# A change to a kernel

A Trainium2 kernel in Tile. Each change is traced through the code before it is run; then its result is given, and at the end why.

## The inputs

From the reference program:

~~~python
D_MODEL = 1024
BATCH = 1
SEQ = 512
DEPTH = 1
CHUNK = 64
N_HEADS_A = 4
HEAD_DIM_A = 64
WIDTH_A = N_HEADS_A * 2 * HEAD_DIM_A
Q_BLOCK = 128
N_HEADS_B = 8
HEAD_DIM_B = 64
WIDTH_B = N_HEADS_B * HEAD_DIM_B
N_PREV_CHUNKS = 8
REL_CLIP = 128
IN_COLS = 3 * WIDTH_A + 3 * WIDTH_B + 2 * D_MODEL
N_EXPERTS = 32
TOP_K = 4
D_FF = 1024
SWIGLU_ALPHA = 1.702
SWIGLU_LIMIT = 7.0
EXPERT_BLOCK = 128
DEEPNORM_ALPHA = (2 * DEPTH) ** 0.25
DEEPNORM_BETA = (8 * DEPTH) ** -0.25
LN_EPS = 1e-5
HEAD_DIM = D_MODEL // 16
NSA_HEADS = 6
NSA_KV_GROUPS = 2
NSA_HPG = NSA_HEADS // NSA_KV_GROUPS
CMP_BLOCK = 32
CMP_STRIDE = 16
CMP_HIDDEN = 2 * HEAD_DIM
SLC_BLOCK = 64
SLC_TOPN = 16
WINDOW = 512
NSA_QBLOCK = 64
FORCE_BONUS = 1000.0
NEG_BIG = -1e30
LB_FLOOR = 1e-30
SB_HEADS = 4
SB_QBLOCK = 128
HG_HEADS = 6
HG_KDIM = HEAD_DIM
HG_VDIM = HEAD_DIM
HG_CHUNK = 64
NUM_BUCKETS = 32
MAX_DISTANCE = 128
D_NSA = NSA_HEADS * HEAD_DIM
D_KV = NSA_KV_GROUPS * HEAD_DIM
D_SB = SB_HEADS * HEAD_DIM
def setup_inputs(seed=0):
    out = dict(first_inputs(seed))
    for name, value in second_inputs(seed + 1).items():
        if name != "x":
            out[name + "_2"] = value
    return out
def setup_inputs(seed=0):
    import zlib
    import numpy as np
    out = dict(_drawn_inputs(seed))
    spreads = {}
    factors = {'b_gate': 8.0,
     'lambda_q1': 24.477,
     'lambda_k1': 3.869,
     'lambda_q2': 4.906,
     'lambda_k2': 6.718,
     'subln_w': 5.452,
     'rel_bias': 8.0,
     'w_branch_b': 3.459,
     'b_router': 8.0,
     'b_exp_in': 8.0,
     'b_exp_out': 8.0,
     'cmp_pos_2': 8.0,
     'w_ck1_2': 5.547,
     'w_ck2_2': 5.529,
     'hg_norm_w_2': 5.943,
     'rel_bias_2': 5.089,
     'ln_b_2': 2.667}
    for name, (base, spread) in spreads.items():
        noise = np.random.default_rng([zlib.crc32(name.encode()), seed]).standard_normal(out[name].shape)
        drawn = base * np.exp(spread * noise) if base else spread * noise
        out[name] = jnp.asarray(drawn.astype(out[name].dtype))
    for name, factor in factors.items():
        out[name] = (out[name] * factor).astype(out[name].dtype)
    return out
~~~

## The kernel

This version passes the check below. Parts that the changes do not touch are left out, as marked.

~~~python
from contextlib import ExitStack
import numpy as np
import concourse.bacc as bacc
import concourse.bass as bass
import concourse.mybir as mybir
import concourse.tile as tile
from concourse._compat import with_exitstack
from concourse.bass_utils import run_bass_kernel_spmd
F32 = mybir.dt.float32
FR = mybir.dt.float32r
BF = mybir.dt.bfloat16
I32 = mybir.dt.int32
U32 = mybir.dt.uint32
AF = mybir.ActivationFunctionType
OP = mybir.AluOpType
AX = mybir.AxisListType
NEG = -1.0e30
ALPHA = 2.0 ** 0.25
NS, NH = 17, 10
LL = 4, 2
CE = 20
LP = 1
HF, SF = 104, 85
GX = 12
OL, OS, OL2, OS2, OE = 1, 1, 3, 1, 26
PK = (0, 2)
GMAX = 7.0 * (1.0 + float(np.tanh(7.0 * 0.851)))
def f(ap):
    return ap.bitcast(F32)
def mix_in(main, fill, nm, nf):
    i = j = 0
    for _ in main:
        i += 1
        while j * nm < i * nf:
            j += 1
            if next(fill, 1):
                break
    for _ in fill:
        pass
class K:
    def __init__(self, tc, ctx, a, out, dbg):
        self.tc, self.nc, self.a, self.out, self.dbg = tc, tc.nc, a, out, dbg
        E = ctx.enter_context
        self.const = E(tc.tile_pool(name="const", bufs=1))
        self.S = E(tc.tile_pool(name="S", bufs=NS))
        self.W = E(tc.tile_pool(name="W", bufs=2))
        self.P = E(tc.tile_pool(name="P", bufs=2, space=bass.MemoryType.PSUM))
        self.D = E(tc.tile_pool(name="D", bufs=1, space=bass.MemoryType.DRAM))
        self.n = 0
        self.ws_init()
    def uid(self, s):
        self.n += 1
        return f"{s}_{self.n}"
    def slot(self, shape, dt=FR, name="s"):
        small = int(np.prod(shape[1:])) <= 1024
        return self.S.tile(shape, dt, name=self.uid(name), tag="H" if small else "S", bufs=NH if small else NS)
    def ps(self, shape, tag, bufs):
        return self.P.tile(shape, F32, name=self.uid(tag), tag=tag, bufs=bufs)
    def mm(self, shape=(128, 512)):
        return self.ps(list(shape), "mm", 4)
    def tp(self, shape=(128, 4, 128)):
        return self.ps(list(shape), "tp", 2)
    def sc(self, shape=(128, 512)):
        return self.ps(list(shape), "sc", 2)
    def w(self, shape, dt, tag, bufs=2):
        return self.W.tile(shape, dt, name=self.uid(tag), tag=tag, bufs=bufs)
    def mm3(self, out, l, r, start, stop, **kw):
        (lh, ll), (rh, rl) = l, r
        mm = self.nc.tensor.matmul
        mm(out, lh, rh, start=start, stop=False, **kw)
        mm(out, lh, rl, start=False, stop=False, **kw)
        mm(out, ll, rh, start=False, stop=stop, **kw)
    def mm3s(self, ops, start, stop):
        for x, y in ((0, 0), (0, 1), (1, 0)):
            for out, l, r in ops:
                self.nc.tensor.matmul(out, l[x], r[y], start=start and x == y, stop=stop and x == 1)
    def split(self, src, hi, lo, scale=1.0):
        nc = self.nc
        nc.scalar.activation(hi, src, AF.Copy, scale=scale)
        if scale == 1.0:
            nc.vector.tensor_tensor(lo, src, f(hi), op=OP.subtract)
        else:
            nc.vector.scalar_tensor_tensor(lo, src, scale, f(hi), op0=OP.mult, op1=OP.subtract)
    def ws_init(self):
        self.plan, self.raws, self.ready = [], [], []
        self.ws_ld = self.ws_sp = self.ws_used = 0
        self.look_l, self.look_s = 2, 1
        self.ws_cap = 1 << 30
    def ws_add(self, shape, *pieces):
        self.plan.append((shape, pieces))
    def ws_cols(self, w, c0, n):
        w3 = w.rearrange("(k p) c -> p k c", p=128)[:, :, c0:c0 + n]
        self.ws_add([128, w3.shape[1], n], (lambda r: r, w3))
    def ws_pump(self, nl, ns):
        nl = min(nl, self.ws_cap, len(self.plan))
        while self.ws_ld < nl:
            shape, pieces = self.plan[self.ws_ld]
            raw = self.slot(shape, F32, "raw")
            for sel, src in pieces:
                self.nc.sync.dma_start(sel(raw), src)
            self.raws.append(raw)
            self.ws_ld += 1
        while self.ws_sp < min(ns, self.ws_ld):
            shape, _ = self.plan[self.ws_sp]
            raw = self.raws[self.ws_sp]
            hi = self.slot(shape, FR, "whi")
            lo = self.slot(shape, FR, "wlo")
            self.split(raw, hi, lo)
            self.raws[self.ws_sp] = None
            self.ready.append((hi, lo))
            self.ws_sp += 1
    def ws_get(self):
        i = self.ws_used
        self.ws_used += 1
        self.ws_pump(i + 1 + self.look_s + self.look_l, i + 1 + self.look_s)
        r = self.ready[i]
        self.ready[i] = None
        return r
    def gb(self, g, b):
        t = self.slot([128, 2, 1024], F32, "gb")
        for i, n in enumerate((g, b)):
            ap = self.a[n]
            self.nc.sync.dma_start(t[:, i, :], bass.AP(tensor=ap.tensor, offset=ap.offset, ap=[[0, 128], [1, 1024]]))
        return t[:, 0, :], t[:, 1, :]
    def consts(self):
        nc, c = self.nc, self.const
        t = self.w([128, 512], I32, "s")
        nc.gpsimd.iota(t[:, :128], pattern=[[1, 128]], base=0, channel_multiplier=-1)
        self.ident = c.tile([128, 128], F32, name="ident")
        nc.vector.tensor_scalar(self.ident, t[:, :128], 0.0, None, op0=OP.is_equal)
        self.ones = c.tile([128, 128], F32, name="ones")
        nc.vector.memset(self.ones, 1.0)
        self.eps = c.tile([128, 1], F32, name="eps")
        nc.vector.memset(self.eps, 1e-5)
        self.mhalf = c.tile([128, 8], F32, name="mhalf")
        nc.vector.memset(self.mhalf, -0.5)
    def dists(self):
        nc = self.nc
        self.dist = self.slot([128, 512], F32, "dist")
        t2 = self.w([128, 512], I32, "s")
        nc.gpsimd.iota(t2, pattern=[[1, 512]], base=-384, channel_multiplier=-1)
        nc.scalar.activation(self.dist, t2, AF.Abs)
# ... lines 143 to 158 left out
    def transp(self, src, i, hi, lo):
        nc = self.nc
        for g in range(2):
            tp = self.tp()
            for k in range(4):
                nc.tensor.transpose(tp[:, k, :], src[:, (4 * g + k) * 128:(4 * g + k + 1) * 128], self.ident)
            self.split(tp, hi[g][:, :, i * 128:(i + 1) * 128], lo[g][:, :, i * 128:(i + 1) * 128])
    def block1(self):
# ... lines 167 to 177 left out
        def gate_cols(n):
            jj, t, x = n // 4, n // 2 % 2, n % 2
            self.ws_cols(w_in, 3072 + t * 1024 + jj * 256 + 128 * x, 128)
# ... lines 181 to 205 left out
        hd = self.D.tile([512, 1024], F32, name="hd")
# ... lines 207 to 214 left out
        def proj_t(ps, w, c):
            for k in range(8):
                self.mm3(ps, (w[0][:, k, c:c + 128], w[1][:, k, c:c + 128]), rt(k), k == 0, k == 7)
                yield
# ... lines 219 to 240 left out
        def scores(qk, i, biases):
            kl = (i + 1) * 128
            sc = [self.sc() for _ in range(2)]
            q = slice(i * 128, i * 128 + 128)
            ps = [slice(0, 64), slice(64, 128)]
            self.mm3s([(sc[s][:, :kl], (qk[p, 0, 0, q], qk[p, 0, 1, q]), (qk[p, 1, 0, :kl], qk[p, 1, 1, :kl]))
                       for s, p in enumerate(ps)], True, True)
            return [self.softmax_exp(sc[s], kl, biases[s][:, 512 - kl:]) for s in range(2)]
# ... lines 249 to 257 left out
            def finish(i, p0):
                self.pT(p0, i, aT)
                yield
                self.pv(o, i, lambda kt: vt[:, kt, vc], aT)
# ... lines 262 to 300 left out
            def finish(i, ps):
                for s, p0 in enumerate(ps):
                    self.pT(p0, i, aTs[s])
                yield
                for s in range(2):
                    self.pv(o[s], i, lambda kt: vt[:, kt, vc], aTs[s])
                    yield
# ... lines 308 to 325 left out
        def gate(n):
            jj, t, x = n // 4, n // 2 % 2, n % 2
            if n % 4 == 0:
                gts[jj] = self.slot([128, 2, 2, 512], F32, "gt")
            ps = self.mm()
            yield from proj_t(ps, self.ws_get(), 0)
            j = 8 * t + 2 * jj + x
            nc.scalar.activation(gts[jj][:, t, x, :], ps, AF.Tanh, scale=0.5, bias=hbg[:, j:j + 1])
# ... lines 334 to 354 left out
        def fill(u):
            if u < 7:
                yield from unit_proj(u + 1)
            for n in range(u, GX if u == 7 else u + 1):
                yield from gate(n)
# ... lines 360 to 374 left out
        sub = c.tile([128, 1], F32, name="sub")
        nc.scalar.dma_start(sub, a["subln_w"].rearrange("(p o) -> p o", o=1))
        bgate = c.tile([128, 16], F32, name="bgate")
        nc.scalar.dma_start(bgate, a["b_gate"])
        lamj = self.w([128, 512], F32, "s")[:, :64]
        lams = c.tile([128, 4], F32, name="lams")
# ... lines 381 to 384 left out
        nlam = c.tile([128, 1], F32, name="nlam")
        nc.vector.scalar_tensor_tensor(nlam, lams[:, 1:2], -0.2, lams[:, 0:1], op0=OP.add, op1=OP.subtract)
        nc.vector.tensor_scalar(sub, sub, 0.8, None, op0=OP.mult)
        hbg = c.tile([128, 16], F32, name="hbg")
        nc.vector.tensor_scalar(hbg, bgate, 0.5, None, op0=OP.mult)
        for u in range(8):
            if u == 2:
                rbd = self.D.tile([128, 8, 384], F32, name="rbd")
                nrb0 = c.tile([128, 8], F32, name="nrb0")
# ... lines 394 to 427 left out
        h1d = self.D.tile([512, 1024], F32, name="h1d")
        self.h1d = h1d
        def sink(i, h1):
            tk = slice(128 * i, 128 * i + 128)
            nc.scalar.dma_start(h1d[tk, :], h1)
            if self.dbg == "h1":
                nc.sync.dma_start(self.out[tk, :], h1)
            self.route(i, h1)
            nc.scalar.activation(self.acc[i // 2][:, i % 2, :], h1, AF.Copy, scale=ALPHA)
# ... lines 437 to 440 left out
        def w_in(e):
            for k in range(8):
                self.ws_add([128, 2048], (lambda r: r, a["w_exp_in"][e, k * 128:(k + 1) * 128, :]))
        def w_out(e):
            for k in range(4):
                self.ws_add([128, 2, 1024], (lambda r: r, a["w_exp_out"][e, k * 256:(k + 1) * 256, :]
                                             .rearrange("(k p) c -> p k c", p=128)))
# ... lines 448 to 454 left out
    def moe_consts(self):
# ... lines 456 to 458 left out
        self.br = c.tile([128, 32], F32, name="br")
# ... lines 460 to 463 left out
        self.iota1 = c.tile([128, 128], F32, name="iota1")
        nc.vector.tensor_copy(self.iota1, it[:, :128])
        self.iota32 = c.tile([128, 32], F32, name="iota32")
# ... lines 467 to 469 left out
        self.tri = c.tile([128, 128], BF, name="tri")
        nc.vector.tensor_scalar(self.tri, it[:, :128], 0.0, None, op0=OP.is_gt)
        self.onesb = c.tile([128, 128], BF, name="onesb")
        nc.vector.memset(self.onesb, 1.0)
        self.pidx = c.tile([128, 1], F32, name="pidx")
        nc.vector.tensor_scalar(self.pidx, it[:, 0:1], -1.0, None, op0=OP.mult)
        self.pbig = c.tile([128, 1], F32, name="pbig")
        nc.vector.tensor_scalar(self.pbig, self.pidx, 65536.0, None, op0=OP.add)
        self.pidx1 = c.tile([128, 1], F32, name="pidx1")
        nc.vector.tensor_scalar(self.pidx1, self.pidx, 1.0, None, op0=OP.add)
        e64 = c.tile([64, 32], FR, name="e64")
# ... lines 481 to 484 left out
        self.selb = c.tile([128, 4, 32], BF, name="selb")
        self.posm = c.tile([128, 4, 32], F32, name="posm")
        self.V = c.tile([128, 4, 32, 4], BF, name="V")
# ... lines 488 to 490 left out
        self.gk = c.tile([128, 4, 4], F32, name="gk")
        self.gate_in = {}
        self.G = c.tile([128, 4, 32], F32, name="G")
        self.ybuf = self.D.tile([2048, 1024], F32, name="ybuf")
        self.identb = c.tile([128, 128], BF, name="identb")
        nc.vector.tensor_copy(self.identb, self.ident)
    def oh4(self, ixf):
        oh = self.w([128, 4, 32], F32, "oh4", 1)
        self.nc.vector.tensor_tensor(oh, self.iota32[:, None, :].to_broadcast([128, 4, 32]),
                                     ixf[:, :, None].to_broadcast([128, 4, 32]), op=OP.is_equal)
        return oh
    def route(self, i, h1):
        nc = self.nc
        hx = self.slot([128, 8, 128], F32, "hx")
        for g in range(2):
            tp = self.tp()
            for k in range(4):
                nc.tensor.transpose(tp[:, k, :], h1[:, (4 * g + k) * 128:(4 * g + k + 1) * 128], self.ident)
            nc.scalar.copy(hx[:, 4 * g:4 * g + 4, :], tp)
        ps = self.sc()
        for k in range(8):
            nc.tensor.matmul(ps[:, :32], hx[:, k, :], self.wr[:, k, :], start=k == 0, stop=k == 7)
        lg = self.w([128, 32], F32, "lg")
        nc.vector.tensor_tensor(lg, ps[:, :32], self.br, op=OP.add)
        mx = self.w([128, 8], F32, "mx", 4)
        nc.vector.max(out=mx, in_=lg)
        ix = self.w([128, 8], U32, "ix")
        nc.vector.max_index(out=ix, in_max=mx, in_values=lg)
        ixf = self.w([128, 4], F32, "ixf", 4)
        nc.vector.tensor_copy(ixf, ix[:, 0:4])
        oh = self.oh4(ixf)
        sel = self.w([128, 32], F32, "sel")
        nc.vector.tensor_reduce(out=sel, in_=oh.rearrange("p j e -> p e j"), axis=AX.X, op=OP.add)
        nc.vector.tensor_copy(self.selb[:, i, :], sel)
        pp = self.sc()
        for j in range(i + 1):
            nc.tensor.matmul(pp[:, :32], self.tri if j == i else self.onesb, self.selb[:, j, :], start=j == 0, stop=j == i)
        nc.vector.scalar_tensor_tensor(self.posm[:, i, :], pp[:, :32], 1.0, sel, op0=OP.add, op1=OP.mult)
        cs = self.w([128, 32], F32, "cs")
        nc.vector.tensor_tensor_scan(cs, sel, self.iota32[:, 0:1].to_broadcast([128, 32]), 0.0, op0=OP.add, op1=OP.add)
        nc.vector.tensor_scalar(self.V[:, i, :, 3], cs, -1.0, 512.0, op0=OP.add, op1=OP.mult)
        nc.vector.tensor_scalar(self.V[:, i, :, 0], self.posm[:, i, :], -1.0, self.pidx1, op0=OP.mult, op1=OP.add)
        self.gate_in[i] = mx, ixf
    def gates_of(self, i):
        nc = self.nc
        mx, ixf = self.gate_in.pop(i)
        nm = self.w([128, 1], F32, "nm")
        nc.vector.tensor_scalar(nm, mx[:, 0:1], -1.0, None, op0=OP.mult)
        g4 = self.w([128, 4], F32, "g4")
        sm = self.w([128, 1], F32, "gsm")
        nc.scalar.activation(g4, mx[:, 0:4], AF.Exp, bias=nm, accum_out=sm)
        nc.vector.reciprocal(sm, sm)
        nc.vector.tensor_scalar(g4, g4, sm, None, op0=OP.mult)
        cm = self.w([128, 4, 4], F32, "cm")
        nc.vector.tensor_tensor(cm, ixf[:, :, None].to_broadcast([128, 4, 4]), ixf[:, None, :].to_broadcast([128, 4, 4]),
                                op=OP.is_gt)
        rk = self.w([128, 4], F32, "rk")
        nc.vector.tensor_reduce(out=rk, in_=cm, axis=AX.X, op=OP.add)
        nc.vector.tensor_tensor(cm, self.iota32[:, 0:4, None].to_broadcast([128, 4, 4]),
                                rk[:, None, :].to_broadcast([128, 4, 4]), op=OP.is_equal)
        nc.vector.tensor_tensor(cm, cm, g4[:, None, :].to_broadcast([128, 4, 4]), op=OP.mult)
        nc.vector.tensor_reduce(out=self.gk[:, i, :], in_=cm, axis=AX.X, op=OP.add)
        oh = self.oh4(ixf)
        nc.vector.tensor_tensor(oh, oh, g4[:, :, None].to_broadcast([128, 4, 32]), op=OP.mult)
        nc.vector.tensor_reduce(out=self.G[:, i, :], in_=oh.rearrange("p j e -> p e j"), axis=AX.X, op=OP.add)
    def moe_bias(self):
        nc, a = self.nc, self.a
        raw = self.slot([64, 2048], F32, "braw")
        for i in range(2):
            nc.scalar.dma_start(raw[32 * i:32 * i + 32, :], a["b_exp_in"])
        self.bin = self.slot([64, 2048], FR, "bin")
        nc.scalar.activation(self.bin, raw, AF.Copy)
        nc.vector.tensor_tensor(raw[32:64, :], raw[32:64, :], f(self.bin[32:64, :]), op=OP.subtract)
        nc.scalar.activation(self.bin[32:64, :], raw[32:64, :], AF.Copy)
        self.bout = self.slot([32, 1024], F32, "bout")
        nc.scalar.dma_start(self.bout, a["b_exp_out"])
        xg = self.slot([128, 2, 1024], F32, "xg")
        nc.gpsimd.memset(xg, 0.0)
        self.xg = [xg[:, i, :] for i in range(2)]
        for i in range(2):
            nc.scalar.dma_start(self.ybuf[1536 + 256 * i:1792 + 256 * i, :].rearrange("(i p) c -> p i c", p=128), xg)
    def acc_bias(self):
        nc = self.nc
        for i in range(4):
            tp = self.tp()
            nc.tensor.transpose(tp[:32, 0, :], self.G[:, i, :], self.ident)
            gT = self.w([32, 128], F32, "gT", 1)
            nc.scalar.copy(gT, tp[:32, 0, :])
            for n in range(2):
                pb = self.sc()
                nsl = slice(512 * n, 512 * n + 512)
                nc.tensor.matmul(pb, gT, self.bout[:, nsl], start=True, stop=True)
                av = self.acc[i // 2][:, i % 2, nsl]
                nc.vector.tensor_tensor(av, av, pb, op=OP.add)
    def onehot(self, e):
        oh = self.w([128, 4, 128], BF, "oh", 1)
        self.nc.vector.tensor_tensor(oh, self.iota1[:, None, :].to_broadcast([128, 4, 128]),
                                     self.posm[:, :, e:e + 1].to_broadcast([128, 4, 128]), op=OP.is_equal)
        return oh
    def moe_index(self, e):
        return self.slots_of(self.onehot(e), [self.V[:, i, e, :] for i in range(4)])
    def slots_of(self, oh, V):
        nc = self.nc
        ps = self.tp()
        for i in range(4):
            nc.tensor.matmul(ps[:, 0, :4], oh[:, i, :], V[i], start=i == 0, stop=i == 3)
        ixf = self.w([128, 2], F32, "sxf")
        nc.vector.tensor_reduce(out=ixf[:, 1:2], in_=ps[:, 0, 0:4], axis=AX.X, op=OP.add)
        nc.vector.tensor_reduce(out=ixf[:, 0:1], in_=ps[:, 0, 0:3], axis=AX.X, op=OP.add)
        ix = self.w([128, 2], I32, "sx", 6)
        nc.vector.tensor_scalar(ix, ixf, self.pbig, None, op0=OP.add)
        return ix.bitcast(U32)
    def moe_gather(self, e, ix):
        nc = self.nc
        xg = self.xg[e % 2]
        nc.gpsimd.indirect_dma_start(out=xg, out_offset=None, in_=self.h1d[:, :],
                                     in_offset=bass.IndirectOffsetOnAxis(ap=ix[:, 0:1], axis=0),
                                     bounds_check=511, oob_is_err=False)
        return xg
    def t128(self, src, scale=1.0):
        nc = self.nc
        xT = [self.slot([128, 8, 128], FR, "xT") for _ in range(2)]
        for g in range(2):
            tp = self.tp()
            for k in range(4):
                nc.tensor.transpose(tp[:, k, :], src[g][:, k * 128:(k + 1) * 128], self.ident)
            ks = slice(4 * g, 4 * g + 4)
            self.split(tp, xT[0][:, ks, :], xT[1][:, ks, :], scale)
        return xT
    def moe_h(self, xT, ones, brow, get):
        nc = self.nc
        hb = [self.mm() for _ in range(4)]
        for n in range(4):
            nc.tensor.matmul(hb[n], ones, brow[:, n * 512:(n + 1) * 512], start=True, stop=False)
        k = n = 0
        while k < 8:
            wh, wl = get()
            for c in range(0, wh.shape[1], 512):
                self.mm3(hb[n], (xT[0][:, k, :], xT[1][:, k, :]), (wh[:, c:c + 512], wl[:, c:c + 512]), False, k == 7)
                k, n = k + n // 3, (n + 1) % 4
        return hb
    def swiglu(self, hb):
        nc = self.nc
        r = []
        for n in range(2):
            t = self.w([128, 512], F32, "s", 2)
            nc.scalar.activation(t, hb[n], AF.Tanh, scale=0.851)
            u = self.w([128, 512], F32, "p", 4)
            nc.scalar.activation(u, hb[2 + n], AF.Identity, bias=1.0)
            nc.vector.scalar_tensor_tensor(t, t, 1.0, hb[n], op0=OP.add, op1=OP.mult)
            nc.vector.tensor_scalar(u, u, 8.0, -6.0, op0=OP.min, op1=OP.max)
            nc.vector.scalar_tensor_tensor(u, t, GMAX, u, op0=OP.min, op1=OP.mult)
            r.append(u)
        return r
    def moe_y(self, aT, get):
        yb = [self.sc() for _ in range(2)]
        k = n = 0
        while k < 8:
            wh, wl = get()
            if len(wh.shape) == 3:
                wh, wl = (x.rearrange("p k c -> p (k c)") for x in (wh, wl))
            for c in range(0, wh.shape[1], 512):
                self.mm3(yb[n], (aT[0][:, k, :], aT[1][:, k, :]), (wh[:, c:c + 512], wl[:, c:c + 512]), k == 0, k == 7)
                k, n = k + n, 1 - n
        return yb
    def y_out(self, yb, ix):
        nc = self.nc
        y = self.slot([128, 1024], F32, "h4")
        for n in range(2):
            nc.scalar.copy(y[:, n * 512:n * 512 + 512], yb[n])
        self.moe_scatter(y, ix)
    def moe_scatter(self, y, ix):
        self.nc.gpsimd.indirect_dma_start(out=self.ybuf[:, :], out_offset=bass.IndirectOffsetOnAxis(ap=ix[:, 1:2], axis=0),
                                          in_=y, in_offset=None, bounds_check=2047, oob_is_err=False)
    def plane(self, k):
        r = []
        for i in range(4):
            yp = self.slot([128, 1024], F32, "yp")
            self.nc.gpsimd.dma_start(yp, self.ybuf[k * 512 + i * 128:k * 512 + i * 128 + 128, :])
            r.append(yp)
        return k, r
    def combine(self, k, yp):
        for i in range(4):
            av = self.acc[i // 2][:, i % 2, :]
            if k in PK:
                self.nc.scalar.activation(yp[i], yp[i], AF.Copy, scale=self.gk[:, i, k:k + 1])
                self.nc.gpsimd.tensor_tensor(av, av, yp[i], op=OP.add)
            else:
                self.nc.vector.scalar_tensor_tensor(av, yp[i], self.gk[:, i, k:k + 1], av, op0=OP.mult, op1=OP.add)
    def count(self):
        nc, c = self.nc, self.const
        pc = self.sc()
        for i in range(4):
            nc.tensor.matmul(pc[:, :32], self.onesb, self.selb[:, i, :], start=i == 0, stop=i == 3)
        self.xb = xb = c.tile([128, 32], F32, name="xb")
        nc.vector.tensor_scalar(xb, pc[:, :32], 128.0, None, op0=OP.is_gt)
        for n in (256.0, 384.0):
            nc.vector.scalar_tensor_tensor(xb, pc[:, :32], n, xb, op0=OP.is_gt, op1=OP.add)
        self.nx = c.tile([128, 2], F32, name="nx")
        nc.vector.tensor_reduce(out=self.nx[:, 0:1], in_=xb, axis=AX.X, op=OP.add)
        nxi = c.tile([128, 2], I32, name="nxi")
        nc.vector.tensor_copy(nxi[:, 0:1], self.nx[:, 0:1])
        self.nxi = nxi
    def overflow(self, free):
        nc, a = self.nc, self.a
        n = nc.values_load(self.nxi[0:1, 0:1], min_val=0, max_val=16)
        with self.tc.If(n > 0):
            with self.tc.For_i(0, n, 1) as j:
                t = self.slot([128, 256], F32, "ovf")
                jf, ef, bf, ecol = (t[:, x:x + 1] for x in range(4))
                cum, le, oe = t[:, 32:64], t[:, 64:96], t[:, 96:128]
                nc.vector.tensor_copy(jf, self.iota32[:, bass.ds(j, 1)])
                nc.vector.tensor_tensor_scan(cum, self.xb, self.iota32[:, 0:1].to_broadcast([128, 32]), 0.0, op0=OP.add, op1=OP.add)
                nc.vector.tensor_scalar(le, cum, jf, None, op0=OP.is_le)
                nc.vector.tensor_reduce(out=ef, in_=le, axis=AX.X, op=OP.add)
                nc.vector.tensor_tensor(le, le, self.xb, op=OP.mult)
                nc.vector.tensor_reduce(out=bf, in_=le, axis=AX.X, op=OP.add)
                nc.vector.tensor_tensor(bf, jf, bf, op=OP.subtract)
                nc.vector.tensor_scalar(bf, bf, 1.0, 128.0, op0=OP.add, op1=OP.mult)
                ei = self.w([128, 1], I32, "ovi", 1)
                nc.vector.tensor_copy(ei, ef)
                er = nc.sync.value_load(ei[0:1, 0:1], min_val=0, max_val=31)
                nc.vector.tensor_scalar(oe, self.iota32, ef, None, op0=OP.is_equal)
                pr = t[:, 128:256].rearrange("p (i e) -> p i e", i=4)
                pos = t[:, 4:8]
                oeb = oe[:, None, :].to_broadcast([128, 4, 32])
                nc.vector.tensor_tensor(pr, self.posm, oeb, op=OP.mult)
                nc.vector.tensor_reduce(out=pos, in_=pr, axis=AX.X, op=OP.add)
                nc.vector.tensor_scalar(pos, pos, bf, None, op0=OP.subtract)
                oh = self.w([128, 4, 128], BF, "oh", 1)
                nc.vector.tensor_tensor(oh, self.iota1[:, None, :].to_broadcast([128, 4, 128]),
                                        pos[:, :, None].to_broadcast([128, 4, 128]), op=OP.is_equal)
                V = self.w([128, 4, 4], BF, "ovV", 1)
                nc.vector.tensor_copy(V, self.V[:, :, 0, :])
                nc.vector.tensor_scalar(V[:, :, 0], pos, -1.0, self.pidx1, op0=OP.mult, op1=OP.add)
                nc.vector.tensor_tensor(pr, self.V[:, :, :, 3], oeb, op=OP.mult)
                nc.vector.tensor_reduce(out=t[:, 8:12], in_=pr, axis=AX.X, op=OP.add)
                nc.vector.tensor_copy(V[:, :, 3], t[:, 8:12])
                ix = self.slots_of(oh, [V[:, i, :] for i in range(4)])
                x = self.moe_gather(free, ix)
                xT = self.t128([x[:, :512], x[:, 512:]])
                nc.vector.tensor_scalar(ecol, self.pidx, 32.0, -32.0, op0=OP.is_ge, op1=OP.mult)
                nc.vector.tensor_tensor(ecol, ecol, self.pidx, op=OP.add)
                e64 = self.w([64, 2], FR, "ove", 1)
                nc.vector.tensor_scalar(e64[:, 0:1], ecol[:64, :], ef[:64, :], None, op0=OP.is_equal)
                w1 = a["w_exp_in"][bass.ds(er, 1)].rearrange("o (k p) c -> p (o k) c", p=128)
                w2 = a["w_exp_out"][bass.ds(er, 1)].rearrange("o (k p) c -> p (o k) c", p=128)
                it = iter([w[:, k, c:c + 512] for w in (w1, w2) for k in range(8) for c in range(0, w.shape[2], 512)])
                def get():
                    raw, hi, lo = self.w([128, 512], F32, "bias", 3), self.w([128, 512], FR, "p", 4), self.w([128, 512], FR, "p", 4)
                    nc.sync.dma_start(raw, next(it))
                    self.split(raw, hi, lo)
                    return hi, lo
                hb = self.moe_h(xT, e64[:, 0:1].to_broadcast([64, 128]), self.bin, get)
                aT = self.t128(self.swiglu(hb), 0.5)
                self.y_out(self.moe_y(aT, get), ix)
    def moe(self):
        nc = self.nc
        self.look_l, self.look_s = LL
        self.ws_cap = self.moe_end
        self.ws_pump(self.ws_used + 5, self.ws_used + 1)
        ix, xg, xT = {}, {}, {}
        for e in range(2):
            ix[e] = self.moe_index(e)
            xg[e] = self.moe_gather(e, ix[e])
        x0 = xg.pop(0)
        xT[0] = self.t128([x0[:, :512], x0[:, 512:]])
        aT = None
        def y(e):
            self.y_out(self.moe_y(aT, self.ws_get), ix.pop(e))
        for e in range(32):
            if e == OE:
                self.overflow(e % 2)
            if e + 2 < 32:
                ix[e + 2] = self.moe_index(e + 2)
                xg[e + 2] = self.moe_gather(e + 2, ix[e + 2])
            if e == CE:
                self.block2_consts()
            if e == 1:
                for i in range(4):
                    self.gates_of(i)
                self.acc_bias()
                self.count()
            pl = {30: (0,), 31: (1,)}.get(e, ())
            if e == 31:
                oh = self.onehot(31)
                tp = self.tp()
                for i in range(4):
                    nc.tensor.matmul(tp[:, i, :], oh[:, i, :], self.identb, start=True, stop=True)
                ohT = self.slot([128, 512], FR, "ohT")
                nc.scalar.copy(ohT, tp.rearrange("p i t -> p (i t)"))
                y(30)
            pl = [self.plane(k) for k in pl]
            hb = self.moe_h(xT.pop(e), self.e64[:, e:e + 1].to_broadcast([64, 128]), self.bin, self.ws_get)
            for x in pl:
                self.combine(*x)
            r = self.swiglu(hb)
            if 0 < e < 31:
                y(e - 1)
            if e == 31:
                pl = [self.plane(k) for k in (2, 3)]
            aT = self.t128(r, 0.5)
            if e + 1 < 32:
                x1 = xg.pop(e + 1)
                xT[e + 1] = self.t128([x1[:, :512], x1[:, 512:]])
        self.ws_cap = self.moe_end + 2
        yb = self.moe_y(aT, self.ws_get)
        for x in pl:
            self.combine(*x)
        yt = self.slot([128, 2, 1024], FR, "yt")
        for n in range(2):
            nsl = slice(512 * n, 512 * n + 512)
            self.split(yb[n], yt[:, 0, nsl], yt[:, 1, nsl])
        def last(i):
            for n in range(2):
                nsl = slice(512 * n, 512 * n + 512)
                ps = self.mm()
                for x in range(2):
                    nc.tensor.matmul(ps, ohT[:, 128 * i:128 * i + 128], yt[:, x, nsl], start=x == 0, stop=x == 1)
                av = self.acc[i // 2][:, i % 2, nsl]
                nc.vector.scalar_tensor_tensor(av, ps, self.G[:, i, 31:32], av, op0=OP.mult, op1=OP.add)
        self.moe_last = last
    def softmax_exp(self, sc, kl, bias):
        nc = self.nc
        s = self.w([128, 512], F32, "s", 2)
        mn = self.w([128, 1], F32, "mn", 4)
        nc.vector.tensor_tensor_reduce(s[:, :kl], sc[:, :kl], bias, op0=OP.add, op1=OP.min, scale=1.0, scalar=3e38,
                                       accum_out=mn)
        p = self.w([128, 512], F32, "p", 4)
        sm = self.w([128, 1], F32, "sm", 6)
        nc.scalar.activation(p[:, :kl], s[:, :kl], AF.Exp, scale=-1.0, bias=mn, accum_out=sm)
        return p, sm
    def pT(self, p, i, aT):
        tp = self.tp()
        for kt in range(i + 1):
            self.nc.tensor.transpose(tp[:, kt, :], p[:, kt * 128:(kt + 1) * 128], self.ident)
        kl = 128 * i + 128
        self.nc.scalar.copy(aT[:, i, :kl], tp.rearrange("p k t -> p (k t)")[:, :kl])
    def pv(self, o, i, v, aT, start=True, stop=True):
        for kt in range(i + 1):
            self.nc.tensor.matmul(o[:, i * 128:(i + 1) * 128], v(kt), aT[:, i, kt * 128:(kt + 1) * 128],
                                  start=start and kt == 0, stop=stop and kt == i)
    def block2_plan(self):
        w, a = self.a["w_in_2"], self.a
        c0 = 0
        for n in [256] * 2 + [128] * 10 + [256, 128, 18] + [128] * 4 + ["w_ck1_2", "w_cv1_2"] + [128] * 11:
            if isinstance(n, str):
                for x in range(2):
                    self.ws_add([128, 8, 128], (lambda r: r, a[n][1024 * x:1024 * x + 1024].rearrange("(k p) c -> p k c", p=128)))
            else:
                self.ws_cols(w, c0, n)
                c0 += n
        for n in range(4):
            self.ws_cols(a["w_out_2"], n * 256, 256)
    def block2_consts(self):
        nc, c, a = self.nc, self.const, self.a
        cs = self.slot([128, 512], F32, "cst")
        nc.scalar.dma_start(cs, a["cst"][:, 0:512])
        self.tmask = c.tile([128, 6, 64], mybir.dt.uint8, name="tmask")
        nc.vector.tensor_copy(self.tmask.rearrange("p a b -> p (a b)"), cs[:, :384])
        self.triI = c.tile([128, 128], F32, name="triI")
        nc.vector.tensor_copy(self.triI, cs[:, 384:512])
        lb = c.tile([128, 6, 3], F32, name="lb")
        nc.scalar.dma_start(lb[:, 0, :], a["hg_lb_2"])
        self.hnw = c.tile([128, 3], F32, name="hnw")
        nc.scalar.dma_start(self.hnw, a["hg_norm_w_2"])
        tt, ts = nc.vector.tensor_tensor, nc.vector.tensor_scalar
        tt(lb[:, 1, :], lb[:, 0, :], lb[:, 0, :], op=OP.subtract)
        nc.scalar.activation(lb[:, 1, :], lb[:, 1, :], AF.Exp)
        nc.vector.reciprocal(lb[:, 2, :], lb[:, 1, :])
        tt(lb[:, 1, :], lb[:, 1, :], lb[:, 2, :], op=OP.mult)
        tt(lb[:, 1, :], lb[:, 1, :], lb[:, 1, :], op=OP.subtract)
        ts(lb[:, 2, :], lb[:, 1, :], 1e-30, None, op0=OP.max)
        ts(lb[:, 4, :], lb[:, 1, :], -1.0, 1.0, op0=OP.mult, op1=OP.add)
        nc.scalar.activation(lb[:, 5, :], lb[:, 4, :], AF.Ln)
        self.lb = lb
    def block2_bias(self):
        nc, c, a = self.nc, self.const, self.a
        t5 = self.slot([32, 384], F32, "t5")
        nc.scalar.dma_start(t5, a["t5"])
        tb = self.w([32, 6], F32, "tb", 1)
        nc.scalar.dma_start(tb, a["rel_bias_2"])
        vec = self.slot([128, 4, 384], F32, "vec")
        self.t5d = self.D.tile([128, 6, 384], F32, name="t5d")
        self.t5f = c.tile([128, 6], F32, name="t5f")
        for h in range(6):
            ps = self.sc()
            nc.tensor.matmul(ps[:, :384], tb[:, h:h + 1].to_broadcast([32, 128]), t5, start=True, stop=True)
            v = vec[:, h % 4, :]
            nc.scalar.activation(v, ps[:, :384], AF.Copy, scale=-1.0)
            nc.gpsimd.memset(v[:, 256:], -NEG)
            nc.vector.tensor_copy(self.t5f[:, h:h + 1], v[:, 0:1])
            nc.scalar.dma_start(self.t5d[:, h, :], v)
        tz = self.slot([128, 6, 256], F32, "tz")
        d = self.t5d
        nc.scalar.dma_start(tz, bass.AP(tensor=d.tensor, offset=d.offset + 127, ap=[[6 * 384 - 1, 128], [384, 6], [1, 256]]))
        bc = self.slot([128, 3, 4, 2, 32], F32, "biasc")
        nc.gpsimd.memset(bc, -NEG)
        for i, (n0, n1, c0) in enumerate(((0, 7, 159), (0, 15, 31), (7, 23, 15), (15, 31, 15))):
            for s in range(2):
                nc.gpsimd.tensor_copy(bc[:, :, i, s, n0:n1], tz[:, 3 * s:3 * s + 3, c0:c0 + 16 * (n1 - n0 - 1) + 1:16])
                if n0:
                    nc.gpsimd.tensor_copy(bc[:, :, i, s, 0:n0], self.t5f[:, 3 * s:3 * s + 3, None].to_broadcast([128, 3, n0]))
        self.biasc = bc
    def block2(self):
        nc, a = self.nc, self.a
        TT, TS, STT, ACT = nc.vector.tensor_tensor, nc.vector.tensor_scalar, nc.vector.scalar_tensor_tensor, nc.scalar.activation
        t2c = self.slot([128, 896], F32, "t2c")
        self.pmask, self.smask, self.sbig, self.m01 = t2c[:, :128], t2c[:, 128:256], t2c[:, 256:384], t2c[:, 384:]
        nc.sync.dma_start(t2c, a["cst"][:, 512:])
        xTh = [self.slot([128, 4, 512], FR, "xTh") for _ in range(2)]
        xTl = [self.slot([128, 4, 512], FR, "xTl") for _ in range(2)]
        x2d = self.D.tile([512, 1024], F32, name="x2d")
        g, b = self.gb("ln2_g", "ln2_b")
        rt = lambda k: (xTh[k // 4][:, k % 4, :], xTl[k // 4][:, k % 4, :])
        rtt = lambda k, i: (xTh[k // 4][:, k % 4, i * 128:(i + 1) * 128], xTl[k // 4][:, k % 4, i * 128:(i + 1) * 128])
        self.look_l, self.look_s = 1, 1
        self.ws_cap = len(self.plan)
        T = {}
        def hv_proj(i, w):
            ps = self.mm()
            for x in range(2):
                for k in range(8):
                    self.mm3(ps[:, 256 * x:256 * x + 256], rtt(k, i), (w[x][0][:, k, :], w[x][1][:, k, :]), k == 0, k == 7)
            nc.scalar.copy(T["hv"][:, i, :], ps)
        for i in range(4):
            self.moe_last(i)
        for i in range(4):
            x2 = self.slot([128, 1024], F32, "h4")
            self.ln(self.acc[i // 2][:, i % 2, :], g, b, x2)
            nc.scalar.dma_start(x2d[i * 128:(i + 1) * 128, :], x2)
            if self.dbg == "x2":
                nc.sync.dma_start(self.out[i * 128:(i + 1) * 128, :], x2)
            self.transp(x2, i, xTh, xTl)
            if i == 0:
                T["hv"] = self.slot([128, 4, 512], F32, "hv")
                whv = [self.ws_get() for _ in range(2)]
            else:
                hv_proj(i - 1, whv)
        hv_proj(3, whv)
        if self.dbg == "x2":
            return
        def proj_t(n=128):
            w = self.ws_get()
            ps = self.mm()
            for k in range(8):
                self.mm3(ps[:n], (w[0][:, k, :], w[1][:, k, :]), rt(k), k == 0, k == 7)
                yield
            self.pj = ps
        def P_fq(j):
            T["hj", j] = self.slot([128, 4, 512], F32, "hj")
            yield from proj_t()
            nc.vector.tensor_copy(T["hj", j][:, 0, :], self.pj)
            yield from proj_t()
            nc.scalar.copy(T["hj", j][:, 1, :], self.pj)
        def P_stick():
            for n, sc in (("sq", 0.125), ("sk", 1.0)):
                T[n] = self.slot([128, 2, 2, 512], FR, n)
                for j in range(2):
                    yield from proj_t()
                    self.split(self.pj, T[n][:, 0, j, :], T[n][:, 1, j, :], scale=sc)
            T["sv"] = self.slot([128, 4, 256], F32, "sv")
            w = self.ws_get()
            for i2 in range(2):
                ps = self.mm()
                for i in range(2):
                    for k in range(8):
                        self.mm3(ps[:, 256 * i:256 * i + 256], rtt(k, 2 * i2 + i), (w[0][:, k, :], w[1][:, k, :]),
                                 k == 0, k == 7)
                        if k % 2:
                            yield
                nc.scalar.copy(T["sv"][:, 2 * i2:2 * i2 + 2, :], ps.rearrange("p (i d) -> p i d", i=2))
        def P_v():
            T["v"] = self.slot([128, 2, 4, 128], F32, "nv")
            yield from proj_t()
            t = self.w([128, 512], F32, "p", 4)
            nc.scalar.copy(t, self.pj)
            tp = self.tp()
            for i in range(4):
                nc.tensor.transpose(tp[:, i, :], t[:, 128 * i:128 * i + 128], self.ident)
            nc.scalar.copy(T["v"][:, 1], tp)
            nc.gpsimd.tensor_copy(T["v"][:, 0], T["hv"][:, :, 384:512])
            T["g"] = self.w([128, 4, 18], F32, "ng", 1)
            yield from proj_t(18)
            t = self.w([128, 512], F32, "p", 4)
            nc.scalar.activation(t[:18], self.pj[:18], AF.Tanh, scale=0.5)
            tp = self.tp()
            for i in range(4):
                nc.tensor.transpose(tp[:, i, :18], t[:18, 128 * i:128 * i + 128], self.ident[:18, :18])
            TS(T["g"], tp[:, :, :18], 0.5, 0.5, op0=OP.mult, op1=OP.add)
            T["k"] = self.slot([128, 2, 2, 512], FR, "nk")
            for t in range(2):
                yield from proj_t()
                self.split(self.pj, T["k"][:, t, 0, :], T["k"][:, t, 1, :])
        def P_compress():
            Ys = []
            pos = self.w([128, 16], F32, "pos", 1)
            nc.sync.dma_start(pos, a["cmp_pos_2"])
            for t in range(2):
                yield from proj_t()
                Yr = self.slot([128, 16, 2, 32], F32, "Yr")
                Y = self.slot([128, 16, 2, 64], FR, "Y")
                Yv = Y.rearrange("p j x (g n) -> p x j g n", g=2)
# ... lines 994 to 1043 left out
        def P_nq():
            nq = [self.slot([128, 2, 2, 512], FR, "nq") for j in range(2)]
            T["nq"] = [nq[j // 2][:, j % 2] for j in range(3)]
            for j in range(3):
                yield from proj_t()
                self.split(self.pj, T["nq"][j][:, 0, :], T["nq"][j][:, 1, :], scale=-0.125)
        def silu(dst):
            t = self.w([128, 512], F32, "s", 2)
            ACT(t, self.pj, AF.Tanh, scale=0.5)
            STT(dst, t, 1.0, self.pj, op0=OP.add, op1=OP.mult)
        mT = {}
        def mslot(j):
            q = j // 4
            if q not in mT:
                mT[q] = self.slot([128, 4, 512], FR, "mTh"), self.slot([128, 4, 512], FR, "mTl")
            return mT[q][0][:, j % 4, :], mT[q][1][:, j % 4, :]
        def P_zh():
            for j in range(3):
                yield from proj_t()
                z = self.slot([128, 512], F32, "z")
                silu(z)
                tp = self.tp()
                for c in range(4):
                    nc.tensor.transpose(tp[:, c, :], T["ho"][:, j, 128 * c:128 * c + 128], self.ident)
                t = self.w([128, 512], F32, "p", 4)
                STT(t, tp.rearrange("p c t -> p (c t)"), self.hnw[:, j:j + 1], z, op0=OP.mult, op1=OP.mult)
                self.split(t, *mslot(5 + j), scale=0.5)
        def P_z():
            z4, z1 = self.slot([128, 4, 512], F32, "z4"), self.slot([128, 512], F32, "z1")
            T["z"] = [z4[:, x, :] for x in range(4)] + [z1]
            for j in range(5):
                yield from proj_t()
                silu(T["z"][j])
        def mix(j, o):
            t = self.w([128, 512], F32, "p", 4)
            for s in range(2):
                hp = slice(64 * s, 64 * s + 64)
                TT(t[hp], T["z"][j][hp], o[s][hp], op=OP.mult)
            self.split(t, *mslot(j), scale=0.5)
        def hgrn():
            T["ho"] = self.slot([128, 3, 512], F32, "ho")
            lb = self.lb
            for j in range(3):
# ... lines 1087 to 1096 left out
                B = f_
# ... lines 1098 to 1121 left out
                for lv in range(6):
                    half = 2 << lv
                    L = S4[:, 2 + lv % 2, :]
# ... lines 1125 to 1127 left out
                    R = Bv[:, :, 0, half - 1:half].to_broadcast([128, 4 * nb, half])
# ... lines 1129 to 1146 left out
                QK = self.slot([128, 2, 512], F32, "hw")
# ... lines 1148 to 1154 left out
                D = self.w([128, 4], F32, "hD")
# ... lines 1156 to 1163 left out
                S = self.w([128, 128], F32, "hS", 2)
# ... lines 1165 to 1167 left out
                for c in range(4):
                    cs = slice(128 * c, 128 * c + 128)
                    if c < 3:
                        U = self.sc()
# ... lines 1172 to 1196 left out
            def pair():
                return self.slot([128, 2, 512], F32, "sa"), self.slot([128, 2, 768], F32, "sb")
            def at(p, kt, x=slice(None)):
                return p[kt > 0][:, x, c0[kt]:c0[kt] + 512 - 128 * kt]
# ... lines 1201 to 1293 left out
                def finish(i, br, ps):
                    for s, p0 in enumerate(ps):
                        self.pT(p0, i, aTs[br][s])
                    yield
                    for s in range(2):
                        self.pv(o[s], i, lambda kt: T["v"][:, br, kt, :], aTs[br][s], False, br == 1 and i == 3)
                        yield
# ... lines 1301 to 1324 left out
        def chain(*gs):
            for x in gs:
                yield from x
# ... lines 1328 to 1371 left out
def tile_kernel(ctx: ExitStack, tc: tile.TileContext, a, out, dbg=None):
    k = K(tc, ctx, a, out, dbg)
    k.block1()
    if dbg not in ("attn", "merged", "h1"):
        k.moe()
        k.block2()
# ... lines 1378 to 1389 left out
    def pair(c0):
        return [c0 + 64 * h + d for h in (0, 3, 1, 4, 2, 5) for d in range(64)]
    def span(c0, n):
        return list(range(c0, c0 + n))
# ... lines 1394 to 1422 left out
def build(arrs, out_shape=(512, 1024), dbg=None):
    nc = bacc.Bacc("TRN2", target_bir_lowering=False, num_devices=1)
    aps = {}
    for n, v in arrs.items():
        aps[n] = nc.dram_tensor(f"in_{n}_dram", v.shape, mybir.dt.from_np(v.dtype), kind="ExternalInput").ap()
    o = nc.dram_tensor("out_0_dram", out_shape, F32, kind="ExternalOutput").ap()
    with tile.TileContext(nc) as tc:
        tile_kernel(tc, aps, o, dbg)
    return nc
def kernel(**inputs):
    arrs = lay_out(inputs)
    nc = build(arrs)
    r = run_bass_kernel_spmd(nc, [{f"in_{n}_dram": v for n, v in arrs.items()}], core_ids=[0])
    return r.results[0]["out_0_dram"].reshape(1, 512, 1024)
~~~

## The check

Each version is built for the chip and then run in the instruction-level simulator with its race detector on. The run must end, and the outputs must be finite and agree with the reference within bounds. A version can fail by a data race, a semaphore race, a deadlock, NaN or inf, wrong values, a read of memory that it has not written, or a refusal by the build. The simulator fills memory that was never written with NaN and refuses most reads of bytes that still belong to an earlier tile. Tile gives a tile its slot at its first write; tiles of one tag take their slots in the order in which the code first writes them, while other ready work may be reordered; a deadlock over slots is found when the kernel is built. The race detector takes semaphore waits and drains, with what follows from them, as order. Queue order serves between TensorE's matmuls and transposes, except in the row-tile case below; on another engine it does not order a compute instruction's write after an earlier compute instruction's read, whatever the distance. It also counts as data races, when nothing orders them, two engines on one PSUM bank and 32-partition quadrant, reads included; two matmuls from different row tiles of one tiling mode into one bank and quadrant; and two Pool instructions in which different Q7 cores both read or both write the same 16 partitions, the cores being counted from each operand's start partition. A wait on an engine's compute instruction covers its earlier compute instructions. Most reads of SBUF or PSUM bytes last written under another tensor's name are refused, padding included.

## Change 1, to the kernel above

~~~diff
--- before.py
+++ after.py
@@ -690,10 +690,10 @@
         nc.vector.tensor_reduce(out=self.nx[:, 0:1], in_=xb, axis=AX.X, op=OP.add)
         nxi = c.tile([128, 2], I32, name="nxi")
         nc.vector.tensor_copy(nxi[:, 0:1], self.nx[:, 0:1])
-        self.nxi = nxi
+        self.n_over = nc.values_load(nxi[0:1, 0:1], min_val=0, max_val=16)
     def overflow(self, free):
         nc, a = self.nc, self.a
-        n = nc.values_load(self.nxi[0:1, 0:1], min_val=0, max_val=16)
+        n = self.n_over
         with self.tc.If(n > 0):
             with self.tc.For_i(0, n, 1) as j:
                 t = self.slot([128, 256], F32, "ovf")
@@ -750,20 +750,20 @@
         self.ws_cap = self.moe_end
         self.ws_pump(self.ws_used + 5, self.ws_used + 1)
         ix, xg, xT = {}, {}, {}
+        def ahead(e):
+            if e < 32:
+                ix[e] = self.moe_index(e)
+                xg[e] = self.moe_gather(e, ix[e])
         for e in range(2):
-            ix[e] = self.moe_index(e)
-            xg[e] = self.moe_gather(e, ix[e])
+            ahead(e)
         x0 = xg.pop(0)
         xT[0] = self.t128([x0[:, :512], x0[:, 512:]])
         aT = None
         def y(e):
             self.y_out(self.moe_y(aT, self.ws_get), ix.pop(e))
         for e in range(32):
-            if e == OE:
-                self.overflow(e % 2)
-            if e + 2 < 32:
-                ix[e + 2] = self.moe_index(e + 2)
-                xg[e + 2] = self.moe_gather(e + 2, ix[e + 2])
+            if e != OE:
+                ahead(e + 2)
             if e == CE:
                 self.block2_consts()
             if e == 1:
@@ -787,6 +787,9 @@
             r = self.swiglu(hb)
             if 0 < e < 31:
                 y(e - 1)
+            if e == OE:
+                self.overflow(e % 2)
+                ahead(e + 2)
             if e == 31:
                 pl = [self.plane(k) for k in (2, 3)]
             aT = self.t128(r, 0.5)
~~~

### Trace

**Step 1. The diff, hunk by hunk.**
- Hunk 1, `count`: `self.nxi = nxi` becomes `self.n_over = nc.values_load(nxi[0:1, 0:1], ...)`. The register load moves from e = 26 to e = 1. It touches const tile `nxi` and engine registers.
- Hunk 1, `overflow`: `n = self.n_over`, used by `tc.If(n > 0)` and `tc.For_i(0, n, 1)`.
- Hunk 2: `ahead(e)` wraps `moe_index` and `moe_gather`, guarded by `e < 32`. It touches tags "oh" (1), "tp" (2), "sxf", "sx" (6) and `self.xg[e % 2]`.
- Hunk 2, loop head: `overflow` leaves the head, and `ahead(e + 2)` is skipped for e = OE = 26.
- Hunk 3: at e = 26, `overflow(0)` and `ahead(28)` now sit after `r = self.swiglu(hb)` and `y(25)`, before `aT = self.t128(r, 0.5)`. This touches tags "p" (4), "s" (2), "mm" (4), "sc" (2), "tp" (2), "bias" (3), "H", "S", "sx".

**Step 2. The moved `values_load`.** Is `nxi[0:1, 0:1]` written before the load? The line directly above, `nc.vector.tensor_copy(nxi[:, 0:1], self.nx[:, 0:1])`, writes it under the same name. `count()` runs at e = 1 and `overflow` at e = 26, so `self.n_over` exists when read. The value holds a register per engine for longer. The static loop in between has `values_load` nowhere else in the printed lines; only the indirect DMAs with `bounds_check` could want registers. The Trainium skill does not say how many registers there are. This is a small build risk, left open.

**Step 3. `ahead` on the ordinary trips.** e = 0 issues `ahead(2)`, e = 25 issues `ahead(27)`, e = 29 issues `ahead(31)`. At e = 30 and 31 the arguments are 32 and 33, which `if e < 32` rejects. This equals the old `if e + 2 < 32`. Indices are unchanged.

**Step 4. The gather buffers at e = 26.** `overflow(26 % 2)` gathers into `self.xg[0]`. That buffer held expert 26's rows, read by `xT[26] = self.t128(...)` at the end of trip 25. `self.xg[1]` holds expert 27, gathered at the head of trip 25 and read at the end of trip 26, so the overflow does not touch it. `ahead(28)` writes `self.xg[0]` after the block, and `xg.pop(28)` comes at the end of trip 27. The written order gather, read, gather holds for both buffers.

**Step 5. Tag "sx", 6 slots.** At the new position `ix[25]` has been popped by `y(25)`. Live are `ix[26]` and `ix[27]`, plus one for the overflow's `slots_of`: 3 of 6. Before the change there were three live plus one. Enough.

**Step 6. PSUM tags at the new position.** `hb` of expert 26 holds all four "mm" slots. Its last readers are in `swiglu`: `activation(t, hb[n], AF.Tanh, ...)`, `activation(u, hb[2 + n], ...)` and `scalar_tensor_tensor(t, t, 1.0, hb[n], ...)`, all written before the `If`. The two "sc" tiles of `y(25)` are read by `nc.scalar.copy(y[...], yb[n])`, also before it. No PSUM tile lives across the block, so the overflow finds 4 + 2 + 2 banks free.

**Step 7. What now lives across the block.** Old position, head of trip 26: `r` of trip 25 had been consumed by `aT = self.t128(r, 0.5)`, so tag "p" had 4 free slots. New position: `swiglu` allocates `u = self.w([128, 512], F32, "p", 4)` twice and returns both in `r`. Their readers are the transposes in `aT = self.t128(r, 0.5)`, which are written after the `If` block. Instructions outside an `If` are not interleaved with those inside it. Their "tp" tiles are first written after the block's own "tp" tiles, so the transposes cannot go ahead of the block: two of the four "p" slots are held for the whole block, and two are left. Does the block need more than two at once?

**Step 8. Tag "p" inside the overflow, first `get` calls.** `get` allocates `hi, lo = self.w([128, 512], FR, "p", 4), self.w([128, 512], FR, "p", 4)`. `moe_h` makes 8 × 4 = 32 calls, each chunk 512 wide, each pair read by one `mm3`. Call these slots C and D. Call 1 writes hi in C, lo in D; `mm3(hb[0], ...)` reads both and frees them. Call 2 takes C and D again after that. Call 32 likewise. With two slots the stream is serial but runs, so `moe_h` is not the stop.

**Step 9. The overflow's own `swiglu` and `t128`.** `self.swiglu(hb)` allocates two more `u` tiles, which take C and D after call 32 is consumed. All four "p" slots are now held: two outer `r`, two inner `u`. `self.t128(self.swiglu(hb), 0.5)` reads the inner pair by transposes. It needs "tp" slots and two "H" slots (`[128, 8, 128]`, 1024 elements, so small), not "p". The inner pair is therefore freed after eight transposes, and `moe_y` with 8 × 2 = 16 `get` calls uses C and D a pair at a time. The peak inside the block is 2. The count 2 + 2 = 4 fits exactly, provided that any free slot of the tag can be handed out. Tile allocates slots from a free pool at first write, so a rotation onto a held slot is not forced by the printed lines.

**Step 10. Can a partial allocation jam?** With tiles of one tag first written in code order: hi1, lo1, hi2, lo2, and so on. hi2 cannot take a slot before lo1 has one, so a pair is never split by a later tile. In `swiglu`, inner u0 follows lo32 and needs one slot freed by `mm3` 32, which depends on nothing later. hi33 follows u1 and waits for the transposes of u0, which need only "tp". lo33 waits for those of u1. No cycle forms.

**Step 11. Tag "H", NH = 10.** Old position, live across the block: `aT` (2) and `xT[26]` (2). New position: `xT[26]` is consumed by `moe_h`, `aT` of expert 25 by `y(25)`, and the "h4" tile by `moe_scatter`. So up to four fewer are held. The block needs "ovf", `xT` (2), `aT` (2) and "h4". Easier than before. `block2_consts` at e = 20 is unmoved.

**Step 12. Tags "S", "s", "oh".** The weight stream holds the same look-ahead (`LL = 4, 2`) at either position, and the block takes only small slots, since `self.slot([128, 1024], F32, "h4")` has 1024 elements. Both "s" tiles of the outer `swiglu` are last read by `scalar_tensor_tensor(u, t, GMAX, u, ...)`, before the block. "oh" was last read by `slots_of` in `ahead(27)`. All free.

**Step 13. `ybuf` order.** The overflow scatter now follows `y(25)` rather than preceding it. Each (token, rank) row belongs to one expert position, so the rows differ. The first `plane` read is at e = 30, after both. The outer `aT` and `hb` are locals of `moe`, untouched by the same names in `overflow`. `moe_plan` is left out, but the block uses its own `get`, so `ws_get` order is unchanged.

**Step 14. Weighing.** Values, gather order and PSUM use are unchanged in effect. The riskiest new access is the overflow's use of tag "p" while the outer `r` holds two of four slots across the `If` and its loop. The lines `hi, lo = ... "p", 4` (one pair per `mm3`) and `aT = self.t128(self.swiglu(hb), 0.5)` (inner pair freed before the next `get`) hold demand at two, which fits with no spare. A build-time slot deadlock there is the main remaining risk, register pressure from step 2 a lesser one. The forecast is that this version passes.

Verdict before the run: it passes the check (chance of passing: 66 in 100).

### Result

The version deadlocked.

~~~text
DeadlockException: Deadlock detected!
Tile hS_3137_15620 (needed by I-15621, InstMemset from kernel.py::1168) is waiting for a slot of tag 'hS' of pool 'W' (bufs=2); all of that tag's slots are held by hS_3047_14941, hS_3092_15256.
Tile p_2472_12174 (needed by I-12087, BassTileConditionalBlock from kernel.py::697) is waiting for a slot of tag 'p' of pool 'W' (bufs=4); only 2 of that tag's slots are held (by p_2437_11995, p_2439_12002), but this control-flow block can't start until as many are free as its body uses.
Tile whi_2653_12751 (needed by I-12753, InstActivation from kernel.py::79) is waiting for a slot of tag 'S' of pool 'S' (bufs=17); all of that tag's slots are held by acc_743_3411, acc_744_3412, bin_740_3400, raw_2448_12045, raw_2451_12063, raw_2646_12713, raw_2649_12731, raw_2652_12749, whi_2449_12047, whi_2452_12065, whi_2647_12715, whi_2650_12733, wlo_2450_12048, wlo_2453_12066, wlo_2648_12716, wlo_2651_12734, xg_742_3406.
If the tiles on a line above must be live at the same time, raise bufs= for their tag or give some of them another tag.
  line 1437, in kernel: nc = build(arrs)
  line 1432, in build: with tile.TileContext(nc) as tc:
~~~

## Trying a fix

The line for tag "p" says that `p_2472_12174`, needed by the conditional block, waits for a slot although only 2 of 4 are held, by `p_2437_11995` and `p_2439_12002`: the block starts only when as many are free as its body uses. `get` names two "p" tiles per call and the inner `swiglu` two more, so the body uses all four. Change 1 writes `self.overflow(e % 2)` after `r = self.swiglu(hb)`, whose two `u` tiles are released by `aT = self.t128(r, 0.5)`, written after the block. Each waits for the other. Step 7's hold is right; step 9's peak of two is not what the block reserves. The "S" and "hS" lines name later tiles, likely stalled behind it. With the tags as they are, the outer pair must be consumed before the block; moving the call below `t128` does that without a larger pool.

~~~diff
--- before.py
+++ after.py
@@ -788,10 +788,10 @@
             if 0 < e < 31:
                 y(e - 1)
+            if e == 31:
+                pl = [self.plane(k) for k in (2, 3)]
+            aT = self.t128(r, 0.5)
             if e == OE:
                 self.overflow(e % 2)
                 ahead(e + 2)
-            if e == 31:
-                pl = [self.plane(k) for k in (2, 3)]
-            aT = self.t128(r, 0.5)
             if e + 1 < 32:
                 x1 = xg.pop(e + 1)
~~~

With `r` transposed first, no "p" tile lives across the block and all four slots can be free. Instead `aT` holds two "H" slots; the body names six ("ovf", two "xT", two of its own `aT`, "h4"), so 8 of 10, against 10 of 10 at the original place. The "tp", "sc" and "mm" tiles are all read before the block. `xT[27]` is still made afterwards from `self.xg[1]`. The early `values_load`, with its long register life, remains the main risk, as nothing has run yet. Chance of passing: 85 in 100.

The patched version passed the check.

The run confirms that the patched version builds and passes; it was not run on a chip. The patch cures the fault for the check, and keeps the early `values_load`, `ahead`, and the overflow after `y(25)`. It gives up only the place of the block, and of `ahead(28)` with it, ahead of `self.t128(r, 0.5)`. The pass does not prove the forecast's count of 8 "H" slots, and the 10 for the original place assumes no small tile from left-out lines. The printed code has one `tc.If`, so no other place needs mending.

## Why change 1 failed

The rule that decides the case comes from the message: "this control-flow block can't start until as many are free as its body uses". A tile that is written before such a block, not used in it and last read after it, by a reader that cannot go ahead of the block, is therefore taken off what the block may ask of that tag. Here two free slots did not suffice, although the body, run one pair at a time, could have managed with two.

In the original kernel the block stood at the head of trip 26, after trip 25's `t128(r, 0.5)`, so no `u` tile was held there.

On a chip. The build stops while the instructions are being ordered, so no program exists and nothing reaches a chip.

The trace in hindsight. Step 7 found the place. Step 9 closed it wrongly: "The peak inside the block is 2. The count 2 + 2 = 4 fits exactly, provided that any free slot of the tag can be handed out." It assumed that the body takes slots tile by tile from whatever is free, and steps 8 and 10 simulated that schedule, although step 7 had noted that an `If` is not interleaved with what surrounds it. Step 10's "No cycle forms" and step 14's "fits with no spare" are therefore false as well: the block never starts, and the readers of `r` stay behind it. The printed code gave reason for doubt: `get` streams 96 "p" tiles through a tag with bufs=4, the readers of `r` sit behind the block, and the original placement left all four slots free. A zero-spare fit resting on an unchecked condition should have led step 14 to forecast deadlock. The register risk of step 2 did not matter: the patched version keeps the early `values_load` and passes.

To carry over. When a `tc.If` block is moved, or a tile comes to live across one, list every tile written before it and read after it, and check whether the body allocates from the same tag. If it does, do not count on the body running in the leftover slots: the block waits at entry for as many free slots as its body uses.
